# First feed-forward block: one more gate tile computed inside the hand-ordered opening, with the bank order, raw-weight reuse and rescaling steps adjusted to match

A Trainium2 kernel in Tile, reviewed for correctness before it was run.

## The reference

~~~python
import math
import jax, jax.numpy as jnp
from jax import lax
import numpy as np
D_MODEL = 1024
BATCH = 1
SEQ = 512
DEPTH = 1
HEAD_DIM = 64
BLK = 128
RMS_EPS = 1e-6
NSA_HEADS = 8
NSA_KV_GROUPS = 2
NSA_CMP_LEN = 32
NSA_CMP_STRIDE = 16
NSA_CMP_HIDDEN = 256
NSA_SLC_LEN = 64
NSA_N_SEL = 16
NSA_WINDOW = 512
DIL_CONFIGS = ((128, 1), (512, 4), (2048, 16))
DIL_HEADS_PER_GROUP = 4
DIL_HEADS = DIL_HEADS_PER_GROUP * len(DIL_CONFIGS)
D_FF = ((8 * D_MODEL // 3 + 127) // 128) * 128
Q_NSA = NSA_HEADS * HEAD_DIM
KV_NSA = NSA_KV_GROUPS * HEAD_DIM
GATE_NSA = NSA_HEADS * 3
QKV_DIL = DIL_HEADS * HEAD_DIM
IN_DIM = Q_NSA + 6 * KV_NSA + GATE_NSA + 3 * QKV_DIL + 2 * D_MODEL
DIL_OUT = DIL_HEADS_PER_GROUP * HEAD_DIM
kernel_name = "hybrid_nsa_dilated_macaron_block"
def rms_norm(x, g):
    xf = x.astype(jnp.float32)
    y = xf * lax.rsqrt(jnp.mean(xf * xf, axis=-1, keepdims=True) + RMS_EPS)
    return (y * g.astype(jnp.float32)).astype(x.dtype)
def swiglu(x, w_gate, w_up, w_down):
    return (jax.nn.silu(x @ w_gate) * (x @ w_up)) @ w_down
def alibi_slopes(n):
    return jnp.asarray(2.0 ** (-8.0 * np.arange(1, n + 1) / n), dtype=jnp.float32)
def masked_softmax(s, mask):
    s = jnp.where(mask, s, -jnp.inf)
    m = jnp.max(s, axis=-1, keepdims=True)
    m = jnp.where(jnp.isfinite(m), m, 0.0)
    p = jnp.exp(s - m)
    den = jnp.maximum(jnp.sum(p, axis=-1, keepdims=True), 1e-30)
    return p / den, (m + jnp.log(den))[..., 0]
def banded_attention(q, k, v, n_prev, max_back, step, slopes):
    N, L, H, hd = q.shape
    G = k.shape[2]
    rep = H // G
    nb = L // BLK
    W = (n_prev + 1) * BLK
    qb = q.reshape(N, nb, BLK, G, rep, hd)
    def windows(t):
        tp = jnp.pad(t, ((0, 0), (n_prev * BLK, 0), (0, 0), (0, 0))).reshape(N, nb + n_prev, BLK, G, hd)
        return jnp.concatenate([tp[:, j:j + nb] for j in range(n_prev + 1)], axis=2)
    kw, vw = windows(k), windows(v)
    s = jnp.einsum('nbqgrd,nbkgd->nbgrqk', qb, kw, preferred_element_type=jnp.float32) * hd ** -0.5
    diff = (jnp.arange(BLK)[:, None] + n_prev * BLK) - jnp.arange(W)[None, :]
    key_abs = jnp.arange(nb)[:, None] * BLK - n_prev * BLK + jnp.arange(W)[None, :]
    s = s - slopes.reshape(G, rep)[:, :, None, None] * (diff * step).astype(jnp.float32)
    mask = ((diff >= 0) & (diff <= max_back))[None, None, None, None] & (key_abs >= 0)[None, :, None, None, None, :]
    p, lse = masked_softmax(s, mask)
    o = jnp.einsum('nbgrqk,nbkgd->nbqgrd', p.astype(v.dtype), vw).reshape(N, L, H, hd)
    lse = lse.transpose(0, 1, 4, 2, 3).reshape(N, L, H)
    return o, lse
def nsa_attention(q, k_cmp, v_cmp, k_slc, v_slc, k_win, v_win, gates,
                  pe_k, w_ck1, w_ck2, pe_v, w_cv1, w_cv2):
    B, S, H, hd = q.shape
    G = NSA_KV_GROUPS
    rep = H // G
    scale = hd ** -0.5
    slopes = alibi_slopes(H)
    sl_gr = slopes.reshape(G, rep)
    pos = jnp.arange(S)
    qg = q.reshape(B, S, G, rep, hd)
    n_cmp = (S - NSA_CMP_LEN) // NSA_CMP_STRIDE + 1
    blk_idx = jnp.arange(n_cmp)[:, None] * NSA_CMP_STRIDE + jnp.arange(NSA_CMP_LEN)[None, :]
    def compress(t, pe, w1, w2):
        tb = t[:, blk_idx] + pe[None, None, :, None, :]
        tb = tb.transpose(0, 1, 3, 2, 4).reshape(B, n_cmp, G, NSA_CMP_LEN * hd)
        return jax.nn.gelu(tb @ w1) @ w2
    kc = compress(k_cmp, pe_k, w_ck1, w_ck2)
    vc = compress(v_cmp, pe_v, w_cv1, w_cv2)
    cmp_end = jnp.arange(n_cmp) * NSA_CMP_STRIDE + NSA_CMP_LEN - 1
    dist_c = pos[:, None] - cmp_end[None, :]
    s_c = jnp.einsum('bsgrd,bcgd->bgrsc', qg, kc, preferred_element_type=jnp.float32) * scale
    s_c = s_c - sl_gr[:, :, None, None] * dist_c.astype(jnp.float32)
    p_cmp, _ = masked_softmax(s_c, dist_c >= 0)
    o_cmp = jnp.einsum('bgrsc,bcgd->bsgrd', p_cmp.astype(vc.dtype), vc).reshape(B, S, H, hd)
    n_slc = S // NSA_SLC_LEN
    c_start = jnp.arange(n_cmp) * NSA_CMP_STRIDE
    s_start = jnp.arange(n_slc) * NSA_SLC_LEN
    overlap = jnp.clip(jnp.minimum(c_start[:, None] + NSA_CMP_LEN, s_start[None, :] + NSA_SLC_LEN)
                       - jnp.maximum(c_start[:, None], s_start[None, :]), 0, None).astype(jnp.float32) / NSA_CMP_LEN
    imp = jnp.einsum('bgrsc,cj->bsgj', p_cmp, overlap)
    jb = jnp.arange(n_slc)[None, :]
    own = (pos // NSA_SLC_LEN)[:, None]
    forced = (jb == 0) | (jb == own) | (jb == own - 1)
    valid = jb * NSA_SLC_LEN <= pos[:, None]
    imp = jnp.where(forced[None, :, None, :], jnp.inf, jnp.where(valid[None, :, None, :], imp, -jnp.inf))
    n_sel = min(NSA_N_SEL, n_slc)
    _, sel = lax.top_k(imp, n_sel)
    kb = k_slc.reshape(B, n_slc, NSA_SLC_LEN, G, hd).transpose(0, 3, 1, 2, 4)
    vb = v_slc.reshape(B, n_slc, NSA_SLC_LEN, G, hd).transpose(0, 3, 1, 2, 4)
    nqb = S // BLK
    bi = jnp.arange(B)[:, None, None, None]
    gi = jnp.arange(G)[None, :, None, None]
    n_keys = n_sel * NSA_SLC_LEN
    def slc_block(args):
        qblk, selblk, qpos = args
        idx = selblk.transpose(0, 2, 1, 3)
        kg = kb[bi, gi, idx].reshape(B, G, BLK, n_keys, hd)
        vg = vb[bi, gi, idx].reshape(B, G, BLK, n_keys, hd)
        kpos = (idx[..., None] * NSA_SLC_LEN + jnp.arange(NSA_SLC_LEN)).reshape(B, G, BLK, n_keys)
        dist = qpos[None, None, :, None] - kpos
        s = jnp.einsum('bqgrd,bgqkd->bgrqk', qblk, kg, preferred_element_type=jnp.float32) * scale
        s = s - sl_gr[None, :, :, None, None] * dist[:, :, None].astype(jnp.float32)
        p, _ = masked_softmax(s, (dist >= 0)[:, :, None])
        return jnp.einsum('bgrqk,bgqkd->bqgrd', p.astype(vg.dtype), vg)
    xs = (qg.reshape(B, nqb, BLK, G, rep, hd).swapaxes(0, 1),
          sel.reshape(B, nqb, BLK, G, n_sel).swapaxes(0, 1),
          pos.reshape(nqb, BLK))
    o_slc = lax.map(slc_block, xs).swapaxes(0, 1).reshape(B, S, H, hd)
    o_win, _ = banded_attention(q, k_win, v_win, NSA_WINDOW // BLK, NSA_WINDOW - 1, 1, slopes)
    g = jax.nn.sigmoid(gates)
    return g[..., 0:1] * o_cmp + g[..., 1:2] * o_slc + g[..., 2:3] * o_win
def dilated_attention(q, k, v):
    B, S, _, hd = q.shape
    hpg = DIL_HEADS_PER_GROUP
    slopes = alibi_slopes(DIL_HEADS).reshape(len(DIL_CONFIGS), hpg)
    outs, lses = [], []
    for gidx, (window, dil) in enumerate(DIL_CONFIGS):
        Lp = -(-S // (dil * BLK)) * dil * BLK
        Ls = Lp // dil
        def strided(t):
            t = jnp.pad(t[:, :, gidx * hpg:(gidx + 1) * hpg], ((0, 0), (0, Lp - S), (0, 0), (0, 0)))
            return t.reshape(B, Ls, dil, hpg, hd).transpose(0, 2, 1, 3, 4).reshape(B * dil, Ls, hpg, hd)
        o, lse = banded_attention(strided(q), strided(k), strided(v), 1, window // dil, dil, slopes[gidx])
        outs.append(o.reshape(B, dil, Ls, hpg, hd).transpose(0, 2, 1, 3, 4).reshape(B, Lp, hpg, hd)[:, :S])
        lses.append(lse.reshape(B, dil, Ls, hpg).transpose(0, 2, 1, 3).reshape(B, Lp, hpg)[:, :S])
    w = jax.nn.softmax(jnp.stack(lses), axis=0)
    o = jnp.sum(w[..., None] * jnp.stack(outs).astype(jnp.float32), axis=0)
    return o.astype(q.dtype)
def token_mixer(h, w_in, pe_k, w_ck1, w_ck2, pe_v, w_cv1, w_cv2, w_nsa_o, w_dil_o, w_mix_out):
    B, S, _ = h.shape
    proj = h @ w_in
    sizes = [Q_NSA, 6 * KV_NSA, GATE_NSA, 3 * QKV_DIL, 2 * D_MODEL]
    q_n, kv_n, g_n, qkv_d, merge = jnp.split(proj, np.cumsum(sizes)[:-1].tolist(), axis=-1)
    q_n = q_n.reshape(B, S, NSA_HEADS, HEAD_DIM)
    kv_n = kv_n.reshape(B, S, 6, NSA_KV_GROUPS, HEAD_DIM)
    g_n = g_n.reshape(B, S, NSA_HEADS, 3)
    o_nsa = nsa_attention(q_n, kv_n[:, :, 0], kv_n[:, :, 1], kv_n[:, :, 2], kv_n[:, :, 3],
                          kv_n[:, :, 4], kv_n[:, :, 5], g_n, pe_k, w_ck1, w_ck2, pe_v, w_cv1, w_cv2)
    qkv_d = qkv_d.reshape(B, S, 3, DIL_HEADS, HEAD_DIM)
    o_dil = dilated_attention(qkv_d[:, :, 0], qkv_d[:, :, 1], qkv_d[:, :, 2])
    y_nsa = o_nsa.reshape(B, S, Q_NSA) @ w_nsa_o
    y_dil = o_dil.reshape(B, S, DIL_OUT) @ w_dil_o
    g_a, g_b = jnp.split(merge, 2, axis=-1)
    y = jax.nn.sigmoid(g_a) * y_nsa + jax.nn.sigmoid(g_b) * y_dil
    return y @ w_mix_out
def setup_inputs(seed: int = 0) -> dict:
    key = jax.random.key(seed)
    ks = iter(jax.random.split(key, 32))
    def w(shape, fan_in):
        return jax.random.normal(next(ks), (DEPTH,) + shape, jnp.float32) * fan_in ** -0.5
    def gain():
        return 1.0 + 0.01 * jax.random.normal(next(ks), (DEPTH, D_MODEL), jnp.float32)
    inp = {}
    inp["x"] = jax.random.normal(next(ks), (BATCH, SEQ, D_MODEL), jnp.float32)
    inp["ffn1_pre"] = gain()
    inp["ffn1_post"] = gain()
    inp["ffn1_w_gate"] = w((D_MODEL, D_FF), D_MODEL)
    inp["ffn1_w_up"] = w((D_MODEL, D_FF), D_MODEL)
    inp["ffn1_w_down"] = w((D_FF, D_MODEL), D_FF)
    inp["mix_pre"] = gain()
    inp["mix_post"] = gain()
    inp["w_in"] = w((D_MODEL, IN_DIM), D_MODEL)
    inp["nsa_pe_k"] = 0.1 * jax.random.normal(next(ks), (DEPTH, NSA_CMP_LEN, HEAD_DIM), jnp.float32)
    inp["nsa_w_ck1"] = w((NSA_CMP_LEN * HEAD_DIM, NSA_CMP_HIDDEN), NSA_CMP_LEN * HEAD_DIM)
    inp["nsa_w_ck2"] = w((NSA_CMP_HIDDEN, HEAD_DIM), NSA_CMP_HIDDEN)
    inp["nsa_pe_v"] = 0.1 * jax.random.normal(next(ks), (DEPTH, NSA_CMP_LEN, HEAD_DIM), jnp.float32)
    inp["nsa_w_cv1"] = w((NSA_CMP_LEN * HEAD_DIM, NSA_CMP_HIDDEN), NSA_CMP_LEN * HEAD_DIM)
    inp["nsa_w_cv2"] = w((NSA_CMP_HIDDEN, HEAD_DIM), NSA_CMP_HIDDEN)
    inp["w_nsa_o"] = w((Q_NSA, D_MODEL), Q_NSA)
    inp["w_dil_o"] = w((DIL_OUT, D_MODEL), DIL_OUT)
    inp["w_mix_out"] = w((D_MODEL, D_MODEL), D_MODEL)
    inp["ffn2_pre"] = gain()
    inp["ffn2_post"] = gain()
    inp["ffn2_w_gate"] = w((D_MODEL, D_FF), D_MODEL)
    inp["ffn2_w_up"] = w((D_MODEL, D_FF), D_MODEL)
    inp["ffn2_w_down"] = w((D_FF, D_MODEL), D_FF)
    return inp
def reference(x, ffn1_pre, ffn1_post, ffn1_w_gate, ffn1_w_up, ffn1_w_down,
              mix_pre, mix_post, w_in, nsa_pe_k, nsa_w_ck1, nsa_w_ck2,
              nsa_pe_v, nsa_w_cv1, nsa_w_cv2, w_nsa_o, w_dil_o, w_mix_out,
              ffn2_pre, ffn2_post, ffn2_w_gate, ffn2_w_up, ffn2_w_down):
    for l in range(DEPTH):
        h = rms_norm(x, ffn1_pre[l])
        x = x + 0.5 * rms_norm(swiglu(h, ffn1_w_gate[l], ffn1_w_up[l], ffn1_w_down[l]), ffn1_post[l])
        h = rms_norm(x, mix_pre[l])
        y = token_mixer(h, w_in[l], nsa_pe_k[l], nsa_w_ck1[l], nsa_w_ck2[l], nsa_pe_v[l],
                        nsa_w_cv1[l], nsa_w_cv2[l], w_nsa_o[l], w_dil_o[l], w_mix_out[l])
        x = x + rms_norm(y, mix_post[l])
        h = rms_norm(x, ffn2_pre[l])
        x = x + 0.5 * rms_norm(swiglu(h, ffn2_w_gate[l], ffn2_w_up[l], ffn2_w_down[l]), ffn2_post[l])
    return x
_drawn_inputs = setup_inputs
def setup_inputs(seed=0):
    import zlib
    import numpy as np
    out = dict(_drawn_inputs(seed))
    spreads = {}
    factors = {'ffn1_pre': 6.258,
     'ffn1_post': 8.0,
     'mix_pre': 5.249,
     'mix_post': 47.695,
     'nsa_pe_k': 8.0,
     'ffn2_pre': 64.0,
     'ffn2_post': 64.0,
     'nsa_pe_v': 8.0}
    for name, (base, spread) in spreads.items():
        noise = np.random.default_rng([zlib.crc32(name.encode()), seed]).standard_normal(out[name].shape)
        drawn = base * np.exp(spread * noise) if base else spread * noise
        out[name] = __import__('jax').numpy.asarray(drawn.astype(out[name].dtype))
    for name, factor in factors.items():
        out[name] = (out[name] * factor).astype(out[name].dtype)
    return out
~~~

## The kernel before

This version passed the check below.

Parts that the change does not touch are left out, as marked.

~~~python
from contextlib import ExitStack
import concourse.bass as bass
import concourse.tile as tile
from concourse import mybir
from concourse.masks import make_identity
F32 = mybir.dt.float32
F32R = mybir.dt.float32r
BF16 = mybir.dt.bfloat16
I32 = mybir.dt.int32
AF = mybir.ActivationFunctionType
OP = mybir.AluOpType
AX = mybir.AxisListType
PSUM = bass.MemoryType.PSUM
P = 128
D = 1024
S = 512
KT = D // P
NT = S // P
DFF = 2816
NF = DFF // P
MIX_TAIL = 8
BUSY = 12
OPEN, SCALED = 2, 6
GATES_AHEAD = 4
LAG = 2
EPS = 1e-6
NCMP = 31
FILL = 1e36
FLOOR = 1e32
C_Q, C_KC, C_VC, C_KS, C_VS, C_KW, C_VW, C_G = 0, 512, 640, 768, 896, 1024, 1152, 1280
C_QD, C_KD, C_VD, C_GA = 1304, 2072, 2840, 3608
SLOTS = dict(x=8, Q=4, KA=4, KB=4, V=4, CP=4, W=2, SP=11, PT=8, of=2, ring=3, CB=1)
ACT_TAGS = dict(E=["Q"] * 4 + ["KA"] * 4 + ["KB"] * 4 + ["x"] * 8 + ["of"] * 2, X=["SP"] * 11,
                O=["PT"] * 8 + ["W"] * 2 + ["CB"], Y=["CP"] * 4 + ["V"] * 2)
SPLIT_TAGS = dict(X=["Q"] * 4 + ["KA"] * 2, O=["V"] * 2 + ["KA"] * 2 + ["KB"] * 4 + ["SP"] * 11 + ["PT"] * 3,
                  Y=["PT"] * 5 + ["W"] * 2 + ["CB"] + ["Q"] * 4)
HOLD_TAGS = ["W"] * 2 + ["Q"] * 4 + ["KA"] * 2 + ["V"] * 2 + ["CB", "ring"]
PS_BUFS = dict(S=3, T=2, V=1, F=2)
PS_TAGS = [t for t in PS_BUFS for _ in range(PS_BUFS[t])]
AFTER_FFN, AFTER_MIX = ("SS", "FF", "SS", "TT"), ("SS", "TT", "FF", "SV")
class Layer:
    def __init__(self, ctx, tc, a):
        self.tc, self.nc, self.a = tc, tc.nc, a
        self.pool = ctx.enter_context(tc.tile_pool(name="sb", bufs=1))
        self.psum = ctx.enter_context(tc.tile_pool(name="ps", bufs=1, space=PSUM))
        self.nps = 0
        self.consts()
    def slot(self, tag, dt=F32, shape=(P, S)):
        return self.pool.tile(list(shape), dt, name=tag + "_s", tag=tag, bufs=SLOTS[tag])
    def sbt(self, tag, shape, dt=F32, bufs=1):
        return self.pool.tile(list(shape), dt, name=tag + "_t", tag=tag, bufs=bufs)
    def bank(self, tag=None):
        if tag is None:
            tag = PS_TAGS[self.nps % 8]
            self.nps += 1
        return self.psum.tile([P, S], F32, name="pb_" + tag, tag="p" + tag, bufs=PS_BUFS[tag])
    def consts(self):
# ... lines 58 to 62 left out
    def raw(self, src, shape):
        r = self.pool.tile([P] + list(shape), F32, name="raw", tag="raw", bufs=3)
        self.nc.sync.dma_start(r, src)
        return r
    def wpair(self, shape):
# ... lines 68 to 71 left out
        for tag in ("whi", "wlo"):
            w = self.pool.tile([P, 1024], F32R, name=tag, tag=tag, bufs=3)[:, :n]
            if len(shape) == 2:
                w = w.rearrange("p (a b) -> p a b", b=shape[1])
            out.append(w)
# ... lines 77 to 80 left out
    def wslots(self, src, tag):
# ... lines 82 to 87 left out
        return out
    def ktiles(self, w):
        return [[v[:, k] for k in range(KT)] for v in w]
    def wsplit(self, src, shape):
        hi, lo = self.wpair(shape)
        self.split(hi, lo, src)
        return hi, lo
    def mm3(self, out, lhi, llo, rhi, rlo, start, stop, skip=False):
        mm = self.nc.tensor.matmul
        mm(out, lhi, rhi, start=start, stop=False, skip_group_check=skip)
# ... lines 98 to 105 left out
    def rstd(self, parts, f=1.0):
        nc = self.nc
        eps = f * f * EPS
        v = self.sbt("rs", [P, 1], bufs=4)
        if len(parts) == 2:
            nc.vector.tensor_scalar(v, parts[0], parts[1], eps, op0=OP.add, op1=OP.add)
        else:
            nc.vector.tensor_scalar(v, parts[0], eps, None, op0=OP.add)
        r = self.sbt("rs2", [P, 1], bufs=4)
        nc.gpsimd.tensor_tensor(out=r, in0=v, in1=self.mhalf, op=OP.pow)
        return r
    def gains(self, vecs):
        out = []
        for v in vecs:
            gs = [self.slot("CP") for _ in range(2)] if v is not None else None
            for h in range(2 if gs else 0):
                self.nc.sync.dma_start(gs[h], v[h * S:(h + 1) * S].partition_broadcast(P))
            out.append(gs)
# ... lines 124 to 136 left out
    def new_xT(self):
        self.xht = self.sbt("xh", [P, KT, S], F32R)
        self.xlt = self.sbt("xl", [P, KT, S], F32R)
        self.xh = [self.xht[:, k] for k in range(KT)]
        self.xl = [self.xlt[:, k] for k in range(KT)]
    def squares(self, t):
        return [self.meansq(x, S) for x in self.x[2 * t:2 * t + 2]]
    def norm_steps(self, t, pre, tags):
        nc = self.nc
        xn = self.sbt("tmp", [P, D], bufs=2)
        c = slice(t * P, (t + 1) * P)
        xh, xl = self.xht, self.xlt
        pt = {}
        def scale(h, r):
# ... lines 151 to 156 left out
        def cast(h):
            self.last_cast = nc.scalar.copy(xh[:, 4 * h:4 * h + 4, c], pt[h].rearrange("p (j c) -> p j c", j=4)).ins
        def rest(h):
            ks = slice(4 * h, 4 * h + 4)
            nc.vector.tensor_sub(xl[:, ks, c], pt[h].rearrange("p (j c) -> p j c", j=4), xh[:, ks, c].bitcast(F32))
        return scale, transpose, cast, rest
    def norm_T(self, t, pre, tags, sq=None):
# ... lines 164 to 173 left out
    def down(self, acts, wload, nk, tail, tags, post, finish):
        nc = self.nc
        gain = None
        self.pending = []
        ms0, y0 = [], []
        for d in range(2):
            banks = [self.bank(tag) for tag in ("STFV", "STFS")[d]]
            held = []
            def mm(t, k, w):
                c = slice(t * P, (t + 1) * P)
                hi, lo = acts[k]
                self.mm3(banks[t], hi[:, c], lo[:, c], w[0], w[1], k == 0, k == nk - 1)
            for k0 in range(0, nk, 2):
                src = wload(d, k0)
                if d == 1 and k0 >= nk - tail:
                    for j in range(2):
                        w = [self.slot(tags.pop(0), F32R) for _ in range(2)]
                        self.split(w[0], w[1], src[:, j])
                        held.append((k0 + j, w))
                else:
                    hi, lo = self.wsplit(src, [2, S])
                    for j in range(2):
                        for t in range(NT):
                            mm(t, k0 + j, (hi[:, j], lo[:, j]))
            if d == 0:
                gain = post()
                for t in range(NT):
                    ms0.append(self.meansq(banks[t], S))
                    nc.vector.tensor_mul(banks[t], banks[t], gain[0][0])
                    y0.append(banks[t])
                continue
            for t in range(NT):
                for k, w in held:
                    mm(t, k, w)
                if t in (1, 2) and self.pending:
                    self.pending.pop(0)()
                r = self.rstd([ms0[t], self.meansq(banks[t], S)])
                y1 = self.slot("ring")
                nc.vector.tensor_mul(y1, banks[t], gain[0][1])
                for x, y in ((self.x[2 * t], y0[t]), (self.x[2 * t + 1], y1)):
                    nc.vector.scalar_tensor_tensor(x, y, r, x, op0=OP.mult, op1=OP.add)
                finish(t, gain[1])
    def ffn(self, wg, wu, wd, post, finish, xsrc, aside=None, opened=None):
        nc = self.nc
        raws = {}
        first = {}
        def unit(n, f, slots=False):
            w = {"g": wg, "u": wu}[n]
            if opened and f == OPEN and n in opened["raws"]:
                raws[n] = opened["raws"].pop(n)
            elif f % 2 == 0:
                raws[n] = self.raw(w[:, f * P:(f + 2) * P].rearrange("(k p) f -> p k f", p=P), [KT, 2 * P])
            src = raws[n][:, :, (f % 2) * P:(f % 2 + 1) * P]
            if slots:
                return self.wslots(src, "SP")
            return self.ktiles(self.wsplit(src, [KT, P]))
        def mms(w, b, lo, hi):
            c = slice(lo, hi)
            for k in range(KT):
                self.mm3(b[:, c], w[0][k], w[1][k], self.xh[k][:, c], self.xl[k][:, c], k == 0, k == KT - 1)
        def weight_sums(p):
            r = self.raw(wd[2 * p * P:(2 * p + 2) * P].rearrange("(e p) d -> p e d", p=P), [2, D])
            b11, b12, b21, b22 = r[:, 0, 0:S], r[:, 0, S:D], r[:, 1, 0:S], r[:, 1, S:D]
            t3 = self.sbt("tmp", [P, D], bufs=2)[:, 0:S]
            nc.vector.tensor_sub(t3, b22, b12)
            nc.vector.tensor_sub(b12, b12, b11)
            nc.vector.tensor_sub(b22, b22, b12)
            nc.vector.tensor_sub(b21, b21, b22)
            nc.sync.dma_start(self.tdram[p][:, 3], t3)
            nc.sync.dma_start(self.tdram[p][:, 0:3], r.rearrange("p e d -> p (e d)")[:, S:4 * S])
        todo = [(n, f) for f in range(NF) for n in "gu"]
        if opened:
            first = opened["first"]
            self.xh, self.xl = opened["x"]
        for tag, (n, f) in zip("" if opened else "TTFS", todo):
            w = unit(n, f, len(first) == 3)
            b = self.bank(tag)
            first[n, f] = w, b
            mms(w, b, 0, 2 * P)
            if len(first) in (2, 3) and self.pending:
                self.pending.pop(0)()
        self.nps = 7
        tags = {n: list(v) for n, v in ACT_TAGS.items()}
        E, O, X, Y = [], [], [], []
        for f in range(NF):
            p, odd = divmod(f, 2)
            if f == 8 and aside:
                aside()
            if opened and f == SCALED:
                self.xh, self.xl = opened["scaled"]
            bs = []
            for n in "gu":
                if (n, f) in first:
                    w, b = first[n, f]
                    if not opened:
                        mms(w, b, 2 * P, S)
                else:
                    w = unit(n, f)
                    b = self.bank()
                    mms(w, b, 0, S)
                    if opened and f < SCALED:
                        opened["step"]()
                bs.append(b)
            act = self.slot(tags["O"].pop(0)) if odd else self.slot("ring")
            if opened and f < SCALED:
                nc.vector.tensor_mul(act, bs[0], opened["row"])
                nc.scalar.activation(act, act, AF.Silu)
                nc.vector.tensor_mul(bs[1], bs[1], opened["row"])
            else:
                nc.scalar.activation(act, bs[0], AF.Silu)
            nc.vector.tensor_mul(act, act, bs[1])
            if not odd:
                ev = act
                weight_sums(p)
                continue
            O.append(act)
            x = self.slot(tags["X"].pop(0))
            if p % 2 == 0:
                y = self.slot(tags["Y"].pop(0))
                Y.append(y)
            h = slice(0, 256), slice(256, 512)
            nc.vector.tensor_add(x[:, h[0]], ev[:, h[1]], act[:, h[1]])
            nc.vector.tensor_sub(x[:, h[1]], ev[:, h[0]], ev[:, h[1]])
            nc.vector.tensor_sub(ev[:, h[1]], x[:, h[0]], ev[:, h[0]])
            nc.vector.tensor_sub(y[:, h[p % 2]], act[:, h[0]], ev[:, h[1]])
            X.append(x)
            hi, lo = [self.slot(tags["E"].pop(0), F32R) for _ in range(2)]
            self.split(hi, lo, ev)
            E.append((hi, lo))
        self.ffn_down(E, O, X, Y, wd, post, finish, xsrc)
    def ffn_down(self, E, O, X, Y, wd, post, finish, xsrc):
        nc = self.nc
        NP = NF // 2
# ... lines 307 to 310 left out
        for i, nm in enumerate(("T1", "T4", "T2", "T3")):
            weights[nm] = lambda a, n, i=i: self.tdram[a:a + n, :, i].rearrange("a p d -> p a d")
        xh = self.sbt("xh", [P, KT, S], F32R)
        xl = self.sbt("xl", [P, KT, S], F32R)
        parts = {"X": [], "O": [], "Y": []}
        def split_next(nm):
            src = {"X": X, "O": O, "Y": Y}[nm]
            i = len(parts[nm])
            if i == len(src):
                return
            if nm == "X" and i < KT:
                hi, lo = xh[:, i], xl[:, i]
            else:
                hi, lo = [self.slot(tags[nm].pop(0), F32R) for _ in range(2)]
            c = slice(0, 256) if nm == "Y" and i == len(src) - 1 else slice(0, S)
            self.split(hi[:, c], lo[:, c], src[i][:, c])
            parts[nm].append((hi, lo))
        def product(a, wname, banks, start, stop, side=None, tail=0, keep=None, between=None):
            held = []
            def mm(t, k, w):
                hi, lo = a(k, t)
                self.mm3(banks[t], hi, lo, w[0], w[1], start and k == 0, stop and k == NP - 1, True)
            for k0 in range(0, NP, 4):
                n = min(4, NP - k0)
                r = self.raw(weights[wname](k0, n), [n, S])
                for k1 in range(0, n, 2):
                    m = min(2, n - k1)
                    if keep and k0 + k1 + m > NP - tail:
                        for j in range(m):
                            w = [self.slot(keep.pop(0), F32R) for _ in range(2)]
                            self.split(w[0], w[1], r[:, k1 + j])
                            held.append((k0 + k1 + j, w))
                        continue
                    hi, lo = self.wsplit(r[:, k1:k1 + m], [m, S])
                    for j in range(m):
                        k = k0 + k1 + j
                        if k >= NP - tail:
                            held.append((k, (hi[:, j], lo[:, j])))
                        else:
                            for t in range(2):
                                mm(t, k, (hi[:, j], lo[:, j]))
                        if side:
                            side(k)
            for t in range(2):
                for k, w in held:
                    mm(t, k, w)
                if t == 0 and between:
                    between()
        def half(lst, off):
# ... lines 360 to 363 left out
        a = [self.bank("F") for _ in range(2)]
        product(half(E, 0), "B11", a, True, False, lambda k: k % 2 == 0 and split_next("X"))
        u2 = [self.slot("ring") for _ in range(2)]
        for t in range(2):
# ... lines 368 to 372 left out
        c = [self.bank("T") for _ in range(2)]
        product(half(parts["X"], 256), "T3", c, True, False, lambda k: k % 2 == 0 and split_next("O"))
        c22 = [self.slot("of") for _ in range(2)]
        for t in range(2):
# ... lines 377 to 407 left out
        def between():
            scaled(2, 0, c[0])
            while self.pending:
                self.pending.pop(0)()
        product(half(parts["O"], 256), "T4", c, False, True, None, 6, list(HOLD_TAGS), between)
        update(2, (c[0], c22[0]))
# ... lines 414 to 418 left out
    def wcols(self, segs):
        w = self.a["w_in"][0]
        n = sum(s[1] for s in segs)
        r = self.pool.tile([P, KT, n], F32, name="raw", tag="raw", bufs=3)
# ... lines 423 to 427 left out
    def proj_T(self, src, bank=None, part=None, w=None):
        if w is None:
            w = [[v[:, k] for k in range(KT)] for v in self.wsplit(src, [KT, P])]
        if bank is None:
            bank = self.bank("F")
        c = slice(*(part or (0, S)))
        for k in range(KT):
            self.mm3(bank[:, c], w[0][k], w[1][k], self.xh[k][:, c], self.xl[k][:, c], k == 0, k == KT - 1)
        return bank, w
    def k_parts(self, b, perm):
# ... lines 438 to 461 left out
    def softmax_rows(self, p, s, w, st_m, st_d):
        nc = self.nc
        nc.vector.tensor_tensor_reduce(p, s, w, -1.0, FLOOR, OP.add, OP.min, st_m)
        nc.scalar.activation(p, p, AF.Exp, bias=st_m, scale=-1.0, accum_out=st_d)
    def distances(self):
# ... lines 467 to 512 left out
    def w_cmp(self, which):
        return self.a["nsa_w_ck1" if which == 0 else "nsa_w_cv1"][0].rearrange("(j p) n -> p j n", p=P)
    def hidden_early(self, which):
        r = self.raw(self.w_cmp(which)[:, 0:8], [8, 256])
# ... lines 517 to 522 left out
    def hidden(self, which, gs, early):
# ... lines 524 to 528 left out
        for u in range(4):
            if u < 2:
                w = early[4 * u:4 * u + 4]
            else:
                hi, lo = self.wsplit(r[:, 4 * u - 8:4 * u - 4], [4, 256])
                w = [(hi[:, i], lo[:, i]) for i in range(4)]
            for i in range(4):
# ... lines 536 to 549 left out
    def compressed(self, u1):
# ... lines 551 to 572 left out
        for k in range(2):
            self.mm3(o, wh[:, k], wl[:, k], hh[:, k], hl[:, k], k == 0, k == 1)
        self.kcs = self.sbt("kcs", [P, 2, 2, 32], F32R)
        self.split(self.kcs[:, :, 0], self.kcs[:, :, 1], o.rearrange("p (g b) -> p g b", g=2))
        o = ob[0:64, 64:128]
        for k in range(2):
            self.mm3(o, hh[:, 2 + k], hl[:, 2 + k], wh[:, 2 + k, 0:64], wl[:, 2 + k, 0:64], k == 0, k == 1)
        self.vcs = [self.sbt(f"vcs{half}", [P, 2 * 64], F32R) for half in range(2)]
        for half, v in enumerate(self.vcs):
# ... lines 582 to 586 left out
    def v_weights(self, n=280):
# ... lines 588 to 590 left out
        for k0, nk in ((0, 3), (3, 3), (6, 2)):
            r = self.pool.tile([P, nk, n], F32, name="raw", tag="raw", bufs=3)
# ... lines 593 to 652 left out
    PLACE = {3: (0, 0), 2: (1, 0), 0: (1, 384), 1: (2, 0)}
    TPLACE = {0: (0, 0), 1: (1, 0), 3: (1, 384), 2: (2, 0)}
# ... lines 655 to 787 left out
    def dil(self, fillers):
# ... lines 789 to 798 left out
        nc.vector.tensor_copy(base2, r4[:, 0:P])
        nc.vector.tensor_scalar(base2, base2, 1.0, FILL, op0=OP.min, op1=OP.mult)
        nc.vector.tensor_add(base2, base2, self.dm[:, 384:512])
        stats, probs, raws, bias = [], [], {}, {}
        def project(g, j):
            if j == 0:
                bias[g] = []
                for n in range(2 if g == 0 else 1):
                    w = self.slot("W")
                    width = 256 if g == 0 else P
                    for m in range(S // width):
                        sl = -slopes[4 * g + 2 * n + m] * (1, 4, 4)[g]
# ... lines 811 to 814 left out
                probs.append([])
                raws["q"] = self.wcols([(C_QD + 256 * g, 256)])
                raws["k"] = self.wcols([(C_KD + 256 * g, 256)])
            b, _ = self.proj_T(raws["q"][:, :, j * P:(j + 1) * P])
            q = self.q_parts(b, perms[g])
            b, _ = self.proj_T(raws["k"][:, :, j * P:(j + 1) * P])
            return (q,) + self.k_parts(b, perms[g])
        def attend(g, j, q, kb, ka):
            st = stats[g]
            for half in range(2):
# ... lines 825 to 827 left out
                if g == 0:
                    for ts in ((1, 2), (3, 0)):
# ... lines 830 to 838 left out
                        for t, ncol, o in blocks:
                            self.softmax_rows(pt[:, o], b[:, o], w[:, 256 - ncol:256], st[:, t, hh, 0:1], st[:, t, hh, 1:2])
                            rows[t] = pt[:, o]
                else:
                    pt = self.slot("SP" if (g == 1 and hh < 3) else ("CB" if (g, hh) == (2, 3) else "CP"))
                    b = self.bank("S")
                    for t in range(NT):
# ... lines 846 to 851 left out
                probs[g].append(rows)
            if j == 1 and g:
                nc.sync.dma_start(self.sdram[g - 1].rearrange("(n r) c -> n r c", r=4), st.rearrange("p t h s -> p t (h s)"))
        prev = None
        for g in range(3):
            for j in range(2):
                cur = (g, j) + project(g, j)
                if prev is not None:
                    attend(*prev)
                    fillers()
# ... lines 862 to 868 left out
        mn = self.sbt("mn", [P, NT, 4])
        nc.vector.tensor_tensor(mn, nat[0][:, :, :, 0], nat[1][:, :, :, 0], op=OP.min)
        nc.vector.tensor_tensor(mn, mn, nat[2][:, :, :, 0], op=OP.min)
        fac = [self.sbt(f"fac{g}", [P, NT, 4]) for g in range(3)]
        z = self.sbt("z", [P, NT, 4])
        zt = self.sbt("zt", [P, NT, 4])
        for g in range(3):
            nc.vector.tensor_sub(fac[g], mn, nat[g][:, :, :, 0])
            self.last_exp = nc.scalar.activation(fac[g], fac[g], AF.Exp).ins
            dst_ = z if g == 0 else zt
            nc.vector.scalar_tensor_tensor(dst_, nat[g][:, :, :, 1], 1e-30, fac[g], op0=OP.max, op1=OP.mult)
            if g:
# ... lines 881 to 883 left out
        for g in range(3):
            nc.vector.tensor_mul(fac[g], fac[g], z)
            if g == 0:
                gf.append(fac[0])
            else:
                nc.sync.dma_start(self.fdram[g - 1].rearrange("(t p) c -> p t c", p=P), fac[g])
                f = self.sbt(f"gf{g}", [P, NT, 4])
# ... lines 891 to 900 left out
        r = self.wcols([(C_VD, 256)])
        ws = [self.wsplit(r[:, 4 * u:4 * u + 4], [4, 256]) for u in range(2)]
        vt.append([])
        for t in range(NT):
            b = self.bank("F")
            c = slice(t * P, (t + 1) * P)
            for k in range(KT):
                w = ws[k // 4]
                self.mm3(b[:, 0:256], self.xh[k][:, c], self.xl[k][:, c], w[0][:, k % 4], w[1][:, k % 4], k == 0, k == KT - 1)
            vt[0].append(keep(b[:, 0:256], 0, t))
        fillers()
        banks = [self.bank(tag) for tag in "SSTT"]
        wv = self.a["w_in"][0][:, C_VD + 256:C_VD + 768]
        for k0 in range(0, KT, 2):
            if k0 % 4 == 0:
                r = self.raw(wv[k0 * P:(k0 + 4) * P].rearrange("(k p) f -> p k f", p=P), [4, S])
            w = self.wsplit(r[:, k0 % 4:k0 % 4 + 2], [2, S])
            for j in range(2):
                xs = [x[k0 + j].rearrange("p (n r) -> p r n", r=4) for x in (self.xh, self.xl)]
                for t in range(NT):
                    self.mm3(banks[t], xs[0][:, t], xs[1][:, t], w[0][:, j], w[1][:, j], k0 + j == 0, k0 + j == KT - 1)
        for g in (1, 2):
            vt.append([keep(banks[t][:, 256 * g - 256:256 * g], g, t) for t in range(NT)])
            fillers()
        def value(g, t, hh):
            return vt[g][t][:, hh].rearrange("p h d -> p (h d)")
        def transposed(g, hh):
# ... lines 928 to 940 left out
            for kbs in ((0, 2), (1, 3)):
                b = self.bank("T")
                o, places = 0, []
                for kk in kbs:
                    qts = [t for t in (kk, kk + 1) if t < NT]
                    for n, t in enumerate(qts):
                        blk = pr[t][:, P:2 * P] if t == kk and t > 0 else pr[t][:, 0:P]
                        nc.tensor.transpose(b[:, o + n * P:o + (n + 1) * P], blk, self.ident)
                    places.append((kk, slice(kk * P, (kk + len(qts)) * P), slice(o, o + len(qts) * P)))
                    o += len(qts) * P
                hi, lo = self.slot("PT", F32R), self.slot("PT", F32R)
                self.split(hi[:, 0:o], lo[:, 0:o], b[:, 0:o])
# ... lines 953 to 974 left out
        pend = {}
        for n in range(len(items) + 1):
            if n < len(items):
                hh, g = items[n]
                pend[n] = transposed(g, hh)
# ... lines 980 to 982 left out
            if g == 0:
                acc = self.slot("ring")
            values(g, hh, pend.pop(n - 1), acc)
            if g < 2:
                continue
# ... lines 988 to 992 left out
            if half == 1:
                hi, lo = [self.slot("W" if j == 0 else "CP", F32R) for _ in range(2)]
                self.split(hi, lo, of)
                self.dh.append(hi)
                self.dl.append(lo)
    def mixer(self, post, finish):
# ... lines 999 to 1004 left out
        def fill(n):
            def f():
                for _ in range(n):
                    u = next(units, None)
                    if u is not None:
                        self.merge_unit(u)
            return f
# ... lines 1012 to 1024 left out
        def load_gates(d):
            if d < KT:
                gates.append([self.slot("KB" if d < 2 else "SP") for _ in range(2)])
                for g, u in zip(gates[d], (d, 8 + d)):
                    nc.sync.dma_start(g, self.gdram[u])
        for d in range(GATES_AHEAD):
            load_gates(d)
        for d in range(KT):
            if d % 2 == 0:
                r = self.pool.tile([P, 4, 256], F32, name="raw", tag="raw", bufs=3)
                for h in range(2):
                    nc.sync.dma_start(r[64 * h:64 * h + 64], wn[h][:, :, d * P:(d + 2) * P])
                w = self.wsplit(r, [4, 256])
                if d % 4 == 0:
                    rd = self.raw(wd[:, :, d * P:(d + 4) * P], [2, 512])
                    w_d = self.wsplit(rd, [2, 512])
            b1, b2 = self.bank(), self.bank()
            c = slice((d % 2) * P, (d % 2 + 1) * P)
            for k in range(4):
                self.mm3(b1, w[0][:, k, c], w[1][:, k, c], self.oh[k], self.ol[k], k == 0, k == 3)
            c = slice((d % 4) * P, (d % 4 + 1) * P)
            for k in range(2):
                self.mm3(b2, w_d[0][:, k, c], w_d[1][:, k, c], self.dh[k], self.dl[k], k == 0, k == 1)
            load_gates(d + GATES_AHEAD)
            g1, g2 = gates[d]
# ... lines 1050 to 1054 left out
            hi, lo = self.slot(ytags[2 * d], F32R), self.slot(ytags[2 * d + 1], F32R)
            self.split(hi, lo, g1)
            ys.append((hi, lo))
        wm = a["w_mix_out"][0]
        raw = {}
        def wload(d, k0):
            if k0 % 4 == 0:
                raw["r"] = self.raw(wm[k0 * P:(k0 + 4) * P, d * S:(d + 1) * S].rearrange("(a p) d -> p a d", p=P), [4, S])
            return raw["r"][:, k0 % 4:k0 % 4 + 2]
        self.load_x(self.xdram)
        self.down(ys, wload, KT, MIX_TAIL, ["SP"] * 11 + ["CB"] + ["KB"] * 4, post, finish)
    def load_x(self, src):
        self.x = []
        for t in range(NT):
            for h in range(2):
                x = self.slot("x")
                self.nc.sync.dma_start(x, src[t * P:(t + 1) * P, h * S:(h + 1) * S])
                self.x.append(x)
    def opening(self, wg, wu):
        nc, a = self.nc, self.a
        ET = mybir.EngineType
        xt = [self.slot("x") for _ in range(KT)]
        raw = [self.pool.tile([P, 4, S], F32, name="raw", tag="raw", bufs=3) for _ in range(2)]
        gcol = self.sbt("gcol", [P, KT])
        xh = [self.slot("SP", F32R) for _ in range(KT)]
        xl = [self.slot(t, F32R) for t in ["KA"] * 4 + ["KB"] * 4]
        def lw(eng, k, n):
            eng.dma_start(raw[k // 4][:, k % 4:k % 4 + n], a["w0"][k * P:(k + n) * P].rearrange("(n p) f -> p n f", p=P))
        nc.scalar.dma_start(gcol, a["g0"])
        lw(nc.scalar, 0, 1)
        for k in range(KT):
            nc.sync.dma_start(xt[k], a["xt"][k * P:(k + 1) * P])
            if k in (0, 1, 3, 5):
                lw(nc.sync, k + 1, 2 if k else 1)
        xn = []
        for t in range(2):
            xn.append(self.sbt("tmp", [P, D], bufs=2))
            nc.sync.dma_start(xn[t], a["x"][0][t * P:(t + 1) * P])
        raws = {"g": self.raw(wg[:, OPEN * P:(OPEN + 2) * P].rearrange("(k p) f -> p k f", p=P), [KT, 2 * P])}
        for t in range(2, NT):
            xn.append(self.sbt("tmp", [P, D], bufs=2))
            nc.sync.dma_start(xn[t], a["x"][0][t * P:(t + 1) * P])
        raws["u"] = self.raw(wu[:, OPEN * P:(OPEN + 2) * P].rearrange("(k p) f -> p k f", p=P), [KT, 2 * P])
        ones = self.sbt("onesq", [P, P])
        nc.gpsimd.memset(ones, 1.0)
        banks = [self.bank(t) for t in "TTFS"]
        rowb = self.bank("V")
        ss = self.sbt("ssum", [P, NT])
        rs = self.sbt("srt", [P, NT])
        with self.tc.manual_schedule(engines={ET.Activation, ET.DVE, ET.PE}):
            for i in range(BUSY):
                nc.tensor.transpose(rowb[:, (i % 4) * P:(i % 4 + 1) * P], self.ident, self.ident)
            w = None
            for k in range(KT):
                if k % 2 == 0:
                    w = [v.rearrange("p (j f) -> p j f", j=2) for v in self.wpair([2 * S])]
                hi, lo = [v[:, k % 2] for v in w]
                src = raw[k // 4][:, k % 4]
                g = gcol[:, k:k + 1]
                if k == 0:
                    nc.vector.tensor_copy(hi, src)
                nc.scalar.mul(xh[k], xt[k], g)
                if k:
                    nc.scalar.copy(hi, src)
                nc.vector.scalar_tensor_tensor(xl[k], xt[k], g, xh[k].bitcast(F32), op0=OP.mult, op1=OP.subtract)
                nc.vector.tensor_sub(lo, src, hi.bitcast(F32))
                for i, (l, r) in enumerate(((hi, xh[k]), (hi, xl[k]), (lo, xh[k]))):
                    for b in range(4):
                        c = slice((b // 2 + 2 * (b % 2)) * P, (b // 2 + 2 * (b % 2) + 1) * P)
                        nc.tensor.matmul(banks[b], l[:, c], r, start=k == 0 and i == 0, stop=k == KT - 1 and i == 2)
            for t in range(NT):
                nc.scalar.activation(xn[t], xn[t], AF.Square, scale=D ** -0.5, accum_out=ss[:, t:t + 1])
            nc.vector.tensor_scalar(ss, ss, EPS, None, op0=OP.add)
            nc.gpsimd.tensor_tensor(out=rs, in0=ss, in1=self.mhalf.to_broadcast([P, NT]), op=OP.pow)
            diag = self.slot("V")
            for t in range(NT):
                nc.vector.tensor_scalar(diag[:, t * P:(t + 1) * P], self.ident, rs[:, t:t + 1], None, op0=OP.mult)
            nc.tensor.matmul(rowb, ones, diag, start=True, stop=True)
            row = self.slot("V")
            nc.scalar.copy(row, rowb)
        self.new_xT()
        scaled = self.xh, self.xl
        left = list(range(KT))
        def step():
            if left:
                k = left.pop(0)
                nc.vector.scalar_tensor_tensor(xt[k], xt[k], gcol[:, k:k + 1], row, op0=OP.mult, op1=OP.mult)
                self.split(scaled[0][k], scaled[1][k], xt[k])
        todo = [(n, f) for f in range(2) for n in "gu"]
        self.pending = []
        return dict(raws=raws, first={nf: (None, b) for nf, b in zip(todo, banks)}, x=(xh, xl), row=row, step=step,
                    scaled=scaled)
    def run(self, out):
        nc, a = self.nc, self.a
        self.xdram = self.tc.dram_tile([S, D], F32, name="xdram")
        self.x2dram = self.tc.dram_tile([S, D], F32, name="x2dram")
        self.tdram = self.tc.dram_tile([NF // 2, P, 4, S], F32, name="tdram")
        opened = self.opening(a["ffn1_w_gate"][0], a["ffn1_w_up"][0])
        def boundary(post, pre, store, tags=None):
            def load():
                return self.gains((post, pre))
            def finish(t, gain):
                if store is not None:
                    for h in range(2):
                        nc.sync.dma_start(store[t * P:(t + 1) * P, h * S:(h + 1) * S], self.x[2 * t + h])
                if pre is not None:
                    if t == 0:
                        self.new_xT()
                    self.pending.append(self.norm_T(t, gain, tags[t]))
            return load, finish
        self.ffn(a["ffn1_w_gate"][0], a["ffn1_w_up"][0], a["ffn1_w_down"][0],
                 *boundary(a["ffn1_post"][0], a["mix_pre"][0], self.xdram, AFTER_FFN), a["x"][0], self.distances, opened)
        self.mixer(*boundary(a["mix_post"][0], a["ffn2_pre"][0], self.x2dram, AFTER_MIX))
        self.ffn(a["ffn2_w_gate"][0], a["ffn2_w_up"][0], a["ffn2_w_down"][0],
                 *boundary(a["ffn2_post"][0], None, out), self.x2dram)
_INS = ['x', 'ffn1_pre', 'ffn1_post', 'ffn1_w_gate', 'ffn1_w_up', 'ffn1_w_down',
        'mix_pre', 'mix_post', 'w_in', 'nsa_pe_k', 'nsa_w_ck1', 'nsa_w_ck2',
        'nsa_pe_v', 'nsa_w_cv1', 'nsa_w_cv2', 'w_nsa_o', 'w_dil_o', 'w_mix_out',
        'ffn2_pre', 'ffn2_post', 'ffn2_w_gate', 'ffn2_w_up', 'ffn2_w_down', 'xt', 'g0', 'w0']
def build(tc, *aps):
    with ExitStack() as ctx:
        layer = Layer(ctx, tc, dict(zip(_INS, aps)))
        layer.run(aps[len(_INS)][0])
def kernel(**inputs):
    import numpy as np
    import concourse.bacc as bacc
    from concourse.bass_utils import run_bass_kernel_spmd
    nc = bacc.Bacc("TRN2", target_bir_lowering=False, num_devices=1)
    arrays, args = {}, []
    inputs = dict(inputs)
    inputs["xt"] = np.asarray(inputs["x"])[0].T
    inputs["g0"] = np.asarray(inputs["ffn1_pre"])[0].reshape(KT, P).T
    inputs["w0"] = np.concatenate([np.asarray(inputs[n])[0][:, 0:2 * P] for n in ("ffn1_w_gate", "ffn1_w_up")], axis=1)
    for name in _INS:
        a = np.ascontiguousarray(inputs[name])
        arrays[f"in_{name}_dram"] = a
        args.append(nc.dram_tensor(f"in_{name}_dram", a.shape, mybir.dt.from_np(a.dtype), kind="ExternalInput").ap())
    args.append(nc.dram_tensor("out_0_dram", (1, S, D), F32, kind="ExternalOutput").ap())
# ... lines 1193 to 1197 left out
~~~

## The change

The opening multiplies the unnormalised input by the first weight tiles while the row norms are still being formed. The change adds gate tile 2 to that block, so the tensor engine has work while ScalarE does the squares and the reciprocal root is computed. A fifth PSUM bank holds the result, and the feed-forward loop picks it up through `first`. The raw weights stay in one shared dictionary, the bank rotation starts one place further on, and the first rescaling step handles two k-tiles because one step call has gone.

~~~diff
--- before.py
+++ after.py
@@ -218,11 +218,9 @@
         raws = {}
         first = {}
         def unit(n, f, slots=False):
             w = {"g": wg, "u": wu}[n]
-            if opened and f == OPEN and n in opened["raws"]:
-                raws[n] = opened["raws"].pop(n)
-            elif f % 2 == 0:
+            if f % 2 == 0 and not (opened and f == OPEN):
                 raws[n] = self.raw(w[:, f * P:(f + 2) * P].rearrange("(k p) f -> p k f", p=P), [KT, 2 * P])
             src = raws[n][:, :, (f % 2) * P:(f % 2 + 1) * P]
             if slots:
                 return self.wslots(src, "SP")
@@ -243,17 +241,18 @@
             nc.sync.dma_start(self.tdram[p][:, 0:3], r.rearrange("p e d -> p (e d)")[:, S:4 * S])
         todo = [(n, f) for f in range(NF) for n in "gu"]
         if opened:
             first = opened["first"]
+            raws = opened["raws"]
             self.xh, self.xl = opened["x"]
         for tag, (n, f) in zip("" if opened else "TTFS", todo):
             w = unit(n, f, len(first) == 3)
             b = self.bank(tag)
             first[n, f] = w, b
             mms(w, b, 0, 2 * P)
             if len(first) in (2, 3) and self.pending:
                 self.pending.pop(0)()
-        self.nps = 7
+        self.nps = 0 if opened else 7
         tags = {n: list(v) for n, v in ACT_TAGS.items()}
         E, O, X, Y = [], [], [], []
         for f in range(NF):
             p, odd = divmod(f, 2)
@@ -1096,9 +1095,9 @@
             nc.sync.dma_start(xn[t], a["x"][0][t * P:(t + 1) * P])
         raws["u"] = self.raw(wu[:, OPEN * P:(OPEN + 2) * P].rearrange("(k p) f -> p k f", p=P), [KT, 2 * P])
         ones = self.sbt("onesq", [P, P])
         nc.gpsimd.memset(ones, 1.0)
-        banks = [self.bank(t) for t in "TTFS"]
+        banks = [self.bank(t) for t in "TTFSF"]
         rowb = self.bank("V")
         ss = self.sbt("ssum", [P, NT])
         rs = self.sbt("srt", [P, NT])
         with self.tc.manual_schedule(engines={ET.Activation, ET.DVE, ET.PE}):
@@ -1122,26 +1121,29 @@
                     for b in range(4):
                         c = slice((b // 2 + 2 * (b % 2)) * P, (b // 2 + 2 * (b % 2) + 1) * P)
                         nc.tensor.matmul(banks[b], l[:, c], r, start=k == 0 and i == 0, stop=k == KT - 1 and i == 2)
             for t in range(NT):
+                if t == 2:
+                    w = self.ktiles(self.wsplit(raws["g"][:, :, 0:P], [KT, P]))
                 nc.scalar.activation(xn[t], xn[t], AF.Square, scale=D ** -0.5, accum_out=ss[:, t:t + 1])
             nc.vector.tensor_scalar(ss, ss, EPS, None, op0=OP.add)
             nc.gpsimd.tensor_tensor(out=rs, in0=ss, in1=self.mhalf.to_broadcast([P, NT]), op=OP.pow)
             diag = self.slot("V")
             for t in range(NT):
                 nc.vector.tensor_scalar(diag[:, t * P:(t + 1) * P], self.ident, rs[:, t:t + 1], None, op0=OP.mult)
+            for k in range(KT):
+                self.mm3(banks[4], w[0][k], w[1][k], xh[k], xl[k], k == 0, k == KT - 1)
             nc.tensor.matmul(rowb, ones, diag, start=True, stop=True)
             row = self.slot("V")
             nc.scalar.copy(row, rowb)
         self.new_xT()
         scaled = self.xh, self.xl
         left = list(range(KT))
         def step():
-            if left:
-                k = left.pop(0)
+            for k in [left.pop(0) for _ in range(min(1 + (len(left) == KT), len(left)))]:
                 nc.vector.scalar_tensor_tensor(xt[k], xt[k], gcol[:, k:k + 1], row, op0=OP.mult, op1=OP.mult)
                 self.split(scaled[0][k], scaled[1][k], xt[k])
-        todo = [(n, f) for f in range(2) for n in "gu"]
+        todo = [(n, f) for f in range(3) for n in "gu"]
         self.pending = []
         return dict(raws=raws, first={nf: (None, b) for nf, b in zip(todo, banks)}, x=(xh, xl), row=row, step=step,
                     scaled=scaled)
     def run(self, out):
~~~

## The check

The check is the build for the chip, then a run in the instruction-level simulator with its race detector on. The run must end, and the outputs must be finite and agree with the reference within bounds. The ways it can end:

A. it passes
B. a data race: two accesses to the same memory (SBUF, PSUM or DRAM) that nothing orders, a PSUM bank conflict among them
C. a semaphore race: a wait that different increments can meet, or an increment or clear that is not ordered with a wait and can change what the wait sees
D. deadlock or hang: instructions wait on each other for ever, whether the build finds the cycle, the simulator stops, or the run times out
E. NaN or inf turns up in an output or on the way
F. wrong values: finite, but they differ from the reference by more than the check allows
G. a read of memory that was never written or still holds another tile's data, or an access out of bounds
H. the build refuses the kernel: no space, an operand or instruction that the hardware rules do not allow, or a check of the builder such as low-precision accumulation
I. the chip stops the program with an error

## The review, before the run

**Which bank holds which tile.** `"TTFSF"` gives five banks, and `todo` now spans three f values. `zip` stops at five pairs: (g,0) T, (u,0) T, (g,1) F, (u,1) S, (g,2) F. The inner loop still runs `for b in range(4)` with column blocks 0, 2, 1, 3, which are g0, u0, g1, u1. `banks[4]` is written only by the new `mm3` loop, from `raws["g"][:, :, 0:P]`. That tile was loaded from columns `OPEN * P` onward, so it is gate tile 2.

**PSUM supply.** T=2, F=2, S=1 and V=1 are in use, within `PS_BUFS`. The rotation then starts at 0, so (u,2) takes S. Before the change, (g,2) took F at index 7 and (u,2) took S, so every later tile keeps its tag. There are 39 calls from 0 instead of 40 from 7. The counter ends at 39 instead of 47, both 7 modulo 8, so the mixer sees the same phase. The third S request, (u,3), waits for the bank of (u,1), which is read at f=1, earlier in program order.

**Raw weights.** `raw` has three slots: the two opening tiles, then g. The u load waits for the first opening tile, whose last readers are the k=3 splits. The new ScalarE copy needs the g load, which takes the third slot and waits for nothing in the block. On the sync queue it stands before the `xn[2]` load, which waits for Square 0. The copy sits after Squares 0 and 1, so no cycle forms.

`raws = opened["raws"]` rebinds the variable that `unit` closes over. At f=2 only u calls `unit`, and the load is skipped. At f=3 both names read their second half. At f=4 both are reloaded. In the second feed-forward `opened` is None, so the condition reduces to `f % 2 == 0`.

**Weight pairs.** `whi`/`wlo` have three slots and the opening uses four pairs. The new pair is the fifth and reuses the k=2,3 slot, freed by matmuls earlier on the tensor queue. The shape `[KT, P]` is 1024 columns and fits. Rebinding `w` is harmless, because the k loop has finished.

**Fixed order inside the block.** ScalarE runs Square, Square, copy, Square, Square. VectorE does the low-part subtraction before the add on `ss`. TensorE does 24 matmuls before `matmul(rowb, ones, diag...)`. Each waits only on earlier work. The body of `split` is not shown. If it used an engine-agnostic operation, its behaviour in `manual_schedule` would be the open question. Explicit ScalarE and VectorE operations are the likely reading, since the opening's own splits use them.

**Rescaling steps.** `step` is called for (u,2) and for both names at f=3, 4 and 5, which is seven calls. The first handles two tiles because `len(left) == KT`, and the other six handle one each. All eight k-tiles of `scaled` are written before `f == SCALED` switches to them. The range is evaluated before any pop, so the count is right.

**Numerics.** Gate tile 2 uses the opening's `xh`, `xl`, scaled by the gain but not by the row norm. The f=2 branch multiplies by `opened["row"]` before Silu, as it did before. The three-product split and its accumulation flags are those of `unit` plus `mms`. The group in `banks[4]` starts at k=0 and owns its bank, so its start flag cannot clear another group's bits, by the zero-region rule on the Trainium skill's PSUM page.

**Slots held.** The SP, KA and KB slots holding the opening's `xh`, `xl` are still needed until f=5, as before. No tag or size was added, so SBUF use is unchanged.

**Least trusted place:** the `wsplit` inside the manually ordered block, because it adds a new DMA dependency and a call whose body is not shown.

A 93%, B 1%, C 0.5%, D 2%, E 0.5%, F 1%, G 0.5%, H 1%, I 0.5%.

Forecast: A

## The result

The version passed the check. It also gave the right result on a Trainium2 chip.

## An earlier try

An earlier version of this change read memory that it had not written, or went out of bounds:

~~~text
RuntimeError: Attempt to read data for sbuf tensor xh_t_329 (id: 56) accessed memory that's uninitialized
~~~

From that version to this one:

~~~diff
--- before.py
+++ after.py
@@ -1116,36 +1116,36 @@
                 if k:
                     nc.scalar.copy(hi, src)
                 nc.vector.scalar_tensor_tensor(xl[k], xt[k], g, xh[k].bitcast(F32), op0=OP.mult, op1=OP.subtract)
                 nc.vector.tensor_sub(lo, src, hi.bitcast(F32))
                 for i, (l, r) in enumerate(((hi, xh[k]), (hi, xl[k]), (lo, xh[k]))):
                     for b in range(4):
                         c = slice((b // 2 + 2 * (b % 2)) * P, (b // 2 + 2 * (b % 2) + 1) * P)
                         nc.tensor.matmul(banks[b], l[:, c], r, start=k == 0 and i == 0, stop=k == KT - 1 and i == 2)
             for t in range(NT):
+                if t == 2:
+                    w = self.ktiles(self.wsplit(raws["g"][:, :, 0:P], [KT, P]))
                 nc.scalar.activation(xn[t], xn[t], AF.Square, scale=D ** -0.5, accum_out=ss[:, t:t + 1])
             nc.vector.tensor_scalar(ss, ss, EPS, None, op0=OP.add)
             nc.gpsimd.tensor_tensor(out=rs, in0=ss, in1=self.mhalf.to_broadcast([P, NT]), op=OP.pow)
             diag = self.slot("V")
             for t in range(NT):
                 nc.vector.tensor_scalar(diag[:, t * P:(t + 1) * P], self.ident, rs[:, t:t + 1], None, op0=OP.mult)
-            w = self.ktiles(self.wsplit(raws["g"][:, :, 0:P], [KT, P]))
             for k in range(KT):
                 self.mm3(banks[4], w[0][k], w[1][k], xh[k], xl[k], k == 0, k == KT - 1)
             nc.tensor.matmul(rowb, ones, diag, start=True, stop=True)
             row = self.slot("V")
             nc.scalar.copy(row, rowb)
         self.new_xT()
         scaled = self.xh, self.xl
         left = list(range(KT))
         def step():
-            if left:
-                k = left.pop(0)
+            for k in [left.pop(0) for _ in range(min(1 + (len(left) == KT), len(left)))]:
                 nc.vector.scalar_tensor_tensor(xt[k], xt[k], gcol[:, k:k + 1], row, op0=OP.mult, op1=OP.mult)
                 self.split(scaled[0][k], scaled[1][k], xt[k])
         todo = [(n, f) for f in range(3) for n in "gu"]
         self.pending = []
         return dict(raws=raws, first={nf: (None, b) for nf, b in zip(todo, banks)}, x=(xh, xl), row=row, step=step,
                     scaled=scaled)
     def run(self, out):
         nc, a = self.nc, self.a
         self.xdram = self.tc.dram_tile([S, D], F32, name="xdram")
~~~

## Which parts matter

Each of these was run through the same check:

- the change without its part at lines 222 to 224 (from `if opened and f == OPEN and n in opened["raws"]:`) of the kernel before: passed the check
- the change without its part at lines 255 to 255 (from `self.nps = 7`) of the kernel before: passed the check

## Why

The place that decides is the count of rescaling steps. The loop calls `opened["step"]()` only for a tile not in `first`, and only while `f < SCALED`. Before the change, gate and up at f = 2 to 5 gave eight calls for eight k-tiles. Now (g,2) is in `first`, so seven calls remain: up at f = 2, then both names at f = 3, 4 and 5.

`min(1 + (len(left) == KT), len(left))` gives 2 on the first call and 1 on the other six, which makes eight tiles. The `range` argument is evaluated once, before any pop, so the first call does not change its own count. At `f == SCALED` the line `self.xh, self.xl = opened["scaled"]` switches to arrays that are then full.

The earlier try popped one tile per call. Seven calls covered k = 0 to 6, and the gate product at f = 6 would read k = 7 of an array that nothing had written there. The simulator stopped on an uninitialised read of `xh_t_329`. The name fits: `new_xT` allocates "xh" through `sbt`, which adds `_t`, while the opening's own `xh` are `SP` slots, named with `_s`. `ffn_down` allocates an "xh" through `sbt` too, so the name alone does not fix the place. The earlier try also had the weight split later in the block. That move changes neither the number of step calls nor what `step` writes. The two edits were not run apart, so the attribution rests on the count and the tensor name.

The raw tiles hold because `raws = opened["raws"]` rebinds the variable `unit` reads. At f = 2 the load is skipped for up, and at f = 3 both names read the second half of the opening's tiles. The run with the old branch in `unit` also passed. There `raws[n] = opened["raws"].pop(n)` takes from and returns to one dictionary, so it is equivalent. Removing the rebinding while keeping the new condition would leave no `"u"` entry at f = 2 and stop the build with a key error (not run).

The bank order is not what keeps the values right. With `self.nps = 7` left in place, (u,2) takes F while (g,1) and (g,2) hold both F banks. It waits for the bank of (g,1), whose readers at f = 1 come earlier in the code. That run passed too. Starting at 0 keeps each later tile on its former tag and gives (u,2) an S bank that is free.

The new group has its own bank, the second F. `k == 0` starts it and the k loop over `banks[4]` is its only writer, so its start flag touches no other open group. The f = 2 branch still multiplies both banks by `opened["row"]`, which the unnormalised `xh` and `xl` need.

The weight pair is the fifth on three slots, so it follows the products of k = 2 and 3, which come earlier on the tensor queue. The gate load fills the third raw slot and stands on the sync queue before the loads that wait for the squares. The split at `t == 2` therefore waits only on earlier work.

The bodies of `split` and most of `mm3` are left out. The pass shows that they work inside the manual block but not on which engines `split` runs. No run shows whether moving the split mattered to correctness. No timing is shown.

## On a chip

A simulator run takes one order of engines and DMAs. The race detector adds a search for accesses that nothing orders, bank conflicts among them; the Trainium skill's PSUM page warns that colliding accesses to one bank and quadrant can give wrong data on the chip. For this version the reported run on a Trainium2 chip gave the right result, which settles the values of that run; nothing shown gives its speed or repeated runs.

## The review in hindsight

The forecast was right. The step that decided it was the count under "Rescaling steps": seven calls, two tiles on the first and one on each of the other six, and all eight written before `f == SCALED`. The earlier try failed with an uninitialised read that this count predicts for one tile per call.

The raw-tile and bank-order arguments are consistent with the two runs that left a part out. Those runs also show that either edit could be left out alone without losing the pass; leaving out both, or the rebinding of `raws`, was not run. The review showed that the tags were preserved but did not ask whether they had to be.

One flaw is real though small. The review named the `wsplit` in the manual block as the least trusted place because of a new DMA dependency and a call whose body is not shown. A count with no slack was in the visible code: one step call fewer would leave a k-tile unwritten. The review closed that point but did not say what would be read if the count were off by one.

## What to carry to other kernels

When work moves out of a loop, list what else that loop did on each trip, and recount every side job that was paced by its calls. Here one tile fewer in the loop meant one step call fewer, and with one k-tile per call, as in the earlier try, a full array became an array with one tile never written. Compare the number of calls before the switch-over with the number of pieces to write. Separate such counts from edits that set an order, such as a bank rotation. Either start passed here, but in another kernel a start that asks for a held bank has to be checked against where that bank is read.
